# A change to a kernel

A Trainium2 kernel in Tile. Each change is traced through the code before it is run; then its result is given, and at the end why.

## The inputs

From the reference program:

~~~python
D_MODEL = 2048
BATCH = 1
SEQ = 256
DEPTH = 1
ATT_HEADS = 8
ATT_KV_HEADS = 2
HEAD_DIM = 128
IDX_HEADS = 8
IDX_DIM = 64
TOPK_MAX = 256
Q_BLOCK = 128
ROPE_THETA = 10000.0
ATT_SCALE = HEAD_DIM ** -0.5
IDX_SCALE = (IDX_HEADS * IDX_DIM) ** -0.5
HG_HEADS = 8
HG_KEY_DIM = 128
HG_VAL_DIM = 128
HG_CHUNK = 64
N_GROUPS = 4
EXPERTS_PER_GROUP = 8
N_EXPERTS = N_GROUPS * EXPERTS_PER_GROUP
EXPERT_FF = D_MODEL // 4
EPS = 1e-6
IN_SPLITS = (ATT_HEADS * HEAD_DIM, ATT_KV_HEADS * HEAD_DIM, ATT_KV_HEADS * HEAD_DIM,
             IDX_HEADS * IDX_DIM, IDX_DIM, IDX_HEADS,
             HG_HEADS * HG_KEY_DIM, HG_HEADS * HG_KEY_DIM, HG_HEADS * HG_VAL_DIM, HG_HEADS * HG_VAL_DIM,
             D_MODEL, D_MODEL)
IN_WIDTH = sum(IN_SPLITS)
kernel_name = 'hybrid_dsa_hgrn2_hmoe_block'
_first_inputs = setup_inputs
_narrow_inputs = setup_inputs
~~~

The reference program's inputs, by name, type and shape:

~~~text
x: float32 [1, 256, 2048]
c: float32 [1, 2048]
positions: int32 [1, 256]
w_ada: float32 [1, 2048, 12288]
b_ada: float32 [1, 12288]
g_norm1: float32 [1, 2048]
w_in: float32 [1, 2048, 10312]
g_head: float32 [1, 8, 128]
hg_lower_bounds: float32 [2, 1024]
w_attn_up: float32 [1, 1024, 2048]
w_hgrn_up: float32 [1, 1024, 2048]
w_out: float32 [1, 2048, 2048]
g_norm2: float32 [1, 2048]
w_router_group: float32 [1, 2048, 4]
b_router_group: float32 [1, 4]
w_router_expert: float32 [1, 2048, 32]
b_router_expert: float32 [1, 32]
w_exp_gate: float32 [1, 32, 2048, 512]
w_exp_up: float32 [1, 32, 2048, 512]
w_exp_down: float32 [1, 32, 512, 2048]
g_final: float32 [2048]
~~~

## The kernel

This version passes the check below. Parts that the changes do not touch are left out, as marked.

~~~python
from contextlib import ExitStack
import numpy as np
import concourse.bass as bass
from concourse import mybir
F32 = mybir.dt.float32
F32R = mybir.dt.float32r
I32 = mybir.dt.int32
AF = mybir.ActivationFunctionType
OP = mybir.AluOpType
AX = mybir.AxisListType
PSUM = bass.MemoryType.PSUM
D = 2048
S = 256
KT = D // 128
EPS = 1e-6
ATT_SCALE = 128 ** -0.5
IDX_SCALE = 512 ** -0.5
TOPK = 64
NEG = -1.0e30
LOWEST = -3.0e38
TAKEN = -3.3e38
C_HQ, C_HF, C_HI, C_HOG, C_GA, C_GH = 2120, 3144, 4168, 5192, 6216, 8264
N_EXP, CAP, FF = 32, 64, 512
FIRST_GROUPS = ((0, 2), (2, 2), (4, 4), (8, 4), (12, 4))
FIRST_DVE = (2, 3)
FIRST_HALVES = 1
FIRST_STEPS, PRODUCT_STEPS = 2, 1
ADA_SKIP = 6
ADA_MODES = "PPDDDDDDDDDDDDDD"
ADA_UNITS = []
for _b in range(0, 16, 2):
    _u = [(_b + i, q) for i in range(2) for q in range(4)]
    ADA_UNITS += _u if ADA_MODES[_b] == ADA_MODES[_b + 1] else sorted(_u, key=lambda x: x[1])
OUT_CHUNKS = tuple((512 * i, 512) for i in range(4))
GATE2_ROWS = ((), (), (0, 1), (2, 3))
FIRST_COLS = [(0, 512), (512, 512), (1024, 512), (1536, 292), (1828, 292), (2120, 512), (2632, 512),
              (C_HF, 512), (C_HI, 512), (C_HF + 512, 512), (C_HI + 512, 512)][:7 + 2 * FIRST_HALVES]
GATHERS = (2, 2) + (4,) * 7
DOWN_CHUNKS = OUT_CHUNKS
LAST_CHUNKS = DOWN_CHUNKS[:3] + ((1536, 256), (1792, 256))
R2, XG = 7, 22
def _two_pi():
    parts, rest = [], 2 * np.pi
    for _ in range(2):
        m, e = np.frexp(rest)
        p = float(np.ldexp(np.floor(m * 4096), e - 12))
        parts.append(p)
        rest -= p
    return parts + [float(np.float32(rest))]
TWO_PI = _two_pi()
K_ID, K_IOTA, K_KEEP = 0, 128, 192
K_U, K_V, K_SU, K_NC, K_INV, K_CH, K_N = 192, 320, 448, 576, 704, 800, 802
def constants():
    k = np.zeros((128, K_N), np.float32)
    i = np.arange(128)
    same = (i[:, None] // 64) == (i[None, :] // 64)
# ... lines 57 to 87 left out
PLACES = {}
# ... lines 89 to 92 left out
def packed(arrays):
    out = {n: np.empty(size, np.float32) for n, size in _end.items()}
    for (name, j, c, n), (_, off, shape) in PLACES.items():
        m = shape[1]
        w = arrays[name][0, 128 * j:128 * (j + m), c:c + n].reshape(m, 128, n)
        out[name][off:off + 128 * m * n] = w.transpose(1, 0, 2).reshape(-1)
    for name in ("w_exp_gate", "w_exp_up"):
        out[name] = np.ascontiguousarray(arrays[name][0].reshape(N_EXP, 4, 4, 128, FF).transpose(0, 1, 3, 2, 4))
    out["w_exp_down"] = np.ascontiguousarray(
        arrays["w_exp_down"][0].reshape(N_EXP, 4, 128, 4, 512).transpose(0, 3, 2, 1, 4))
    return out
class Block:
    def __init__(self, nc, tc, a):
        self.nc, self.tc, self.a = nc, tc, a
        with ExitStack() as ctx:
            self.ctx = ctx
            self.cst = ctx.enter_context(tc.tile_pool(name="cst", bufs=1))
            self.big = ctx.enter_context(tc.tile_pool(name="big", bufs=1))
            self.psum = ctx.enter_context(tc.tile_pool(name="ps", bufs=1, space=PSUM))
            self.n = 0
            self.sec = "a"
            with tc.tile_pool(name="dense", bufs=1, reuse_waits="tile") as self.dn:
# ... lines 115 to 120 left out
            with tc.tile_pool(name="moe", bufs=1, reuse_waits="tile") as self.moe:
                self.experts()
    def name(self, s):
        self.n += 1
        return f"{self.sec}_{s}{self.n}"
    def t8(self, shape, dt=F32):
        return self.big.tile(shape, dt, name=self.name("t8"), tag="t8", bufs=8)
    def t2(self, shape, dt=F32, tag="t2"):
        return self.dn.tile(shape, dt, name=self.name("t2"), tag=tag, bufs=25)
    def t1(self, shape, dt=F32):
        return self.dn.tile(shape, dt, name=self.name("t1"), tag="t1", bufs=6)
    def sm(self, shape, dt=F32):
        n = int(np.prod(shape[1:]))
        return self.dn.tile(shape, dt, name=self.name("sm"), tag="sm" if n <= 32 else "smm", bufs=40 if n <= 32 else 8)
    def keep(self, shape, dt=F32):
        return self.cst.tile(shape, dt, name=self.name("c"))
    def keepd(self, shape, dt=F32):
        return self.dn.tile(shape, dt, name=self.name("d"))
    def step(self, n=1):
        sec = self.sec
        for _ in range(n):
            while self.side:
                try:
                    next(self.side[0])
                    break
                except StopIteration:
                    self.side.pop(0)
        self.sec = sec
    def acc(self):
        return self.psum.tile([128, 512], F32, name=self.name("acc"), tag="acc", bufs=4)
    def misc(self):
        return self.psum.tile([128, 512], F32, name=self.name("ps"), tag="misc", bufs=3)
    def adabank(self):
        return self.psum.tile([128, 512], F32, name=self.name("ada"), tag="ada", bufs=1)
    def unit(self, key):
        array, off, shape = PLACES[key]
        t = self.big.tile(shape, F32, name=self.name("u"), tag="ring", bufs=4)
        n = int(np.prod(shape[1:]))
        self.nc.sync.dma_start(t.rearrange("p a b -> p (a b)"),
                               self.a[array][off:off + 128 * n].rearrange("(p n) -> p n", n=n))
        return t
    def rsqrt(self, v, n):
# ... lines 163 to 168 left out
        t, u = self.sm([128, 32]), self.sm([128, 32])
        for third in (True, False):
            nc.vector.tensor_mul(t[:, :n], y, v)
            nc.vector.tensor_mul(t[:, :n], t[:, :n], y)
            if third:
# ... lines 174 to 176 left out
                nc.vector.scalar_tensor_tensor(y, t[:, :n], 1.0, y, op0=OP.add, op1=OP.mult)
            else:
                nc.vector.tensor_scalar(t[:, :n], t[:, :n], -0.5, 1.5, op0=OP.mult, op1=OP.add)
                nc.vector.tensor_mul(y, y, t[:, :n])
        return y
    def mean_eps(self, ss, n):
        v = self.sm([128, 32])
        self.nc.vector.tensor_scalar(v[:, :ss.shape[-1]], ss, 1.0 / n, EPS, op0=OP.mult, op1=OP.add)
        return v[:, :ss.shape[-1]]
    def split_psum(self, ps, hi, lo, scale=1.0):
        nc = self.nc
        nc.scalar.activation(hi, ps, AF.Copy, scale=scale)
        if scale == 1.0:
            nc.vector.tensor_sub(lo, ps, hi.bitcast(F32))
        else:
            nc.vector.scalar_tensor_tensor(lo, ps, scale, hi.bitcast(F32), op0=OP.mult, op1=OP.subtract)
    def split_w(self, raw, n):
        nc = self.nc
        m = raw.shape[1]
        hi = self.dn.tile([128, m, n], F32R, name=self.name("wr"), tag="wr", bufs=3)
        lo = self.dn.tile([128, m, n], F32R, name=self.name("wl"), tag="wl", bufs=3)
        nc.scalar.activation(hi, raw, AF.Copy)
        nc.vector.tensor_sub(lo, raw, hi.bitcast(F32))
        return hi, lo
    def product(self, src, nk, c0, n, left, ps):
        nc = self.nc
        m = 1024 // n
        for u in range(nk // (2 * m)):
            raw = self.unit((src, 2 * m * u, c0, n))
            for q in range(2):
                hi, lo = self.split_w(raw[:, m * q:m * q + m, :], n)
                for jj in range(m):
                    j = m * (2 * u + q) + jj
# ... lines 210 to 214 left out
    def three(self, out, lr, ll, hi, lo, start, stop):
        mm = self.nc.tensor.matmul
        mm(out, lr, hi, start=start, stop=False)
        mm(out, lr, lo, start=False, stop=False)
        mm(out, ll, hi, start=False, stop=stop)
    def prepare(self):
# ... lines 221 to 225 left out
        crow = self.dn.tile([16, 128], F32, name="crow")
# ... lines 227 to 229 left out
        for t in range(2):
            x = self.t8([128, D])
            nc.sync.dma_start(x, a["x"][0, t * 128:(t + 1) * 128, :])
            self.xt.append(x)
        rows = self.dn.tile([128, 128], F32, name="rows")
# ... lines 235 to 238 left out
        grow = self.dn.tile([16, 128], F32, name="grow")
        q.dma_start(grow, a["g_final"].rearrange("(r f) -> r f", f=128))
        self.k, self.grow = k, grow
        self.ident = k[:, K_ID:K_ID + 128]
        self.U, self.V, self.SU, self.NC = [kd[:, i - K_KEEP:i - K_KEEP + 128] for i in (K_U, K_V, K_SU, K_NC)]
        self.inv = kd[:, K_INV - K_KEEP:K_INV - K_KEEP + 96]
# ... lines 245 to 251 left out
        ps = self.misc()
        nc.tensor.transpose(ps[:, :16], crow, self.ident[:16, :16])
        th = self.sm([128, 32])
        nc.scalar.activation(th[:, :16], ps[:, :16], AF.Tanh, scale=0.5)
        ca = self.keepd([128, 16])
        nc.vector.scalar_tensor_tensor(ca, th[:, :16], 1.0, ps[:, :16], op0=OP.add, op1=OP.mult)
# ... lines 258 to 267 left out
        ps = self.misc()
        nc.tensor.transpose(ps[:, :128], rows, self.ident)
        nc.vector.tensor_copy(cols, ps[:, :128])
        self.cols = cols
# ... lines 272 to 274 left out
    def first_norm(self):
        nc = self.nc
        self.yT = [self.t8([128, 8, 256]) for _ in range(2)]
        s1 = self.sm([128, 2])
        for t in range(2):
            ss = self.sm([128, 4])
            scr = self.misc()
            for c in range(4):
                nc.scalar.activation(scr, self.xt[t][:, c * 512:(c + 1) * 512], AF.Square, accum_out=ss[:, c:c + 1])
            nc.vector.tensor_reduce(s1[:, t:t + 1], ss, axis=AX.X, op=OP.add)
        r = self.rsqrt(self.mean_eps(s1, D), 2)
        for t in range(2):
            dg = self.t1([128, 128])
            nc.vector.tensor_scalar(dg, self.ident, r[:, t:t + 1], None, op0=OP.mult)
            for g in range(4):
# ... lines 290 to 314 left out
        ps = self.misc()
# ... lines 316 to 319 left out
        ps = self.misc()
# ... lines 321 to 323 left out
    def ada_columns(self, part, rhs):
        n, m = rhs.shape[-1], part.shape[-1] // 128
        ps = self.misc()
        for i in range(m):
            self.nc.tensor.matmul(ps[:, n * i:n * i + n], part[:, i * 128:(i + 1) * 128], rhs, start=True, stop=True)
        return ps[:, 0:m * n].rearrange("p (i r) -> p i r", r=n)
# ... lines 330 to 365 left out
    def gate_room(self, b):
        t = self.t2([128, 512])
        self.nc.gpsimd.memset(t, 0.0)
        c0 = (32 * 128, 80 * 128)[b // 12] + 512 * (b % 4)
        self.nc.gpsimd.dma_start(t[0:1, :], self.a["b_ada"][:, c0:c0 + 512])
        self.gates_in[b] = t
    def gate_rows(self, b, out):
        ps = self.misc()
        self.nc.tensor.matmul(ps, self.ones, self.gates_in[b], start=True, stop=True)
        self.nc.scalar.activation(out, ps, AF.Copy)
    def first_columns(self):
# ... lines 377 to 380 left out
        self.zi = [self.dn.tile([128, 584], F32, name=self.name("zi"), tag="zi", bufs=2) for _ in range(2)]
# ... lines 382 to 416 left out
        for g, (j0, nk) in enumerate(groups):
# ... lines 418 to 430 left out
            G = self.sm([128, nk, 2])
# ... lines 432 to 475 left out
    def forget(self, hh, z):
        nc = self.nc
        AB = []
# ... lines 479 to 484 left out
        A, B = AB
# ... lines 486 to 491 left out
    def left_h(self, j, t):
        s = slice(t * 128, (t + 1) * 128)
        return self.hr[j // 8][:, j % 8, s], self.hl[j // 8][:, j % 8, s]
# ... lines 495 to 534 left out
    def attention(self):
# ... lines 536 to 609 left out
        for t in range(2):
            nk = 128 * (t + 1)
            for g in range(2):
# ... lines 613 to 619 left out
                P = []
                for i2 in range(2):
# ... lines 622 to 628 left out
                    L = self.t2([128, 2, 256])
# ... lines 630 to 656 left out
    def dense_columns(self, c0):
        ps = [self.acc(), self.acc()]
        self.product("w_in", KT, c0, 512, self.left_h, ps)
        return ps
    def gate2(self, dst, ps, tmp):
        self.nc.scalar.activation(tmp, ps, AF.Tanh, scale=0.5)
        self.nc.vector.scalar_tensor_tensor(dst, tmp, 1.0, ps, op0=OP.add, op1=OP.mult)
    def middle_columns(self):
        self.sec = "hcol"
        nc, a = self.nc, self.a
        for hh in range(FIRST_HALVES, 2):
            self.forget(hh, self.dense_columns(C_HF + 512 * hh))
            ps = self.dense_columns(C_HI + 512 * hh)
            for t in range(2):
                v = self.t2([128, 512])
                nc.scalar.activation(v, ps[t], AF.Copy)
                self.v[t][hh] = v
        self.hog_columns()
# ... lines 675 to 677 left out
    def hog_columns(self):
        self.sec = "hog"
        nc, a = self.nc, self.a
        for hh in range(2):
            g = self.t2([128, 512])
            gh = a["g_head"].rearrange("o h v -> o (h v)")[:, hh * 512:(hh + 1) * 512]
            nc.gpsimd.dma_start(g, gh.to_broadcast([128, 512]))
            nc.vector.tensor_scalar(g, g, 0.5, None, op0=OP.mult)
            ps = self.dense_columns(C_HOG + 512 * hh)
# ... lines 687 to 691 left out
    def heads(self, x):
        return x.rearrange("p (h d) -> p h d", d=128)
    def hgrn(self):
# ... lines 695 to 699 left out
        for i in range(2):
            m = self.t2([128, 4, 128])
            nc.gpsimd.memset(m, 0.0)
            attm.append(m)
        self.yhT = [self.t8([128, 8, 256], F32R) for _ in range(2)]
        state = [None, None]
        late = []
        for hh in range(2):
            for t in range(2):
# ... lines 709 to 715 left out
                cum, rest, last = self.misc(), self.misc(), self.misc()
                mm(cum, self.U, lf, start=True, stop=True)
                mm(rest, self.V, lf, start=True, stop=True)
                for h in range(4):
                    mm(last[:, 2 * h:2 * h + 2], lf[:, h * 128:(h + 1) * 128], self.half, start=True, stop=True)
                qd, kd, ke = self.t2([128, 512]), self.t2([128, 512]), self.t2([128, 512])
                dec = self.sm([128, 4, 2])
                nc.scalar.activation(qd, cum, AF.Exp)
                nc.scalar.activation(kd, cum, AF.Exp, scale=-1.0)
                nc.scalar.activation(ke, rest, AF.Exp)
                nc.scalar.activation(dec, last[:, 0:8].rearrange("p (h c) -> p h c", c=2), AF.Exp)
# ... lines 727 to 731 left out
                T = []
                for src in (qd, kd):
                    ps = self.misc()
                    for h in range(4):
                        nc.tensor.transpose(ps[:, h * 128:(h + 1) * 128], src[:, h * 128:(h + 1) * 128], self.ident)
                    d = self.t2([128, 4, 128])
                    nc.scalar.activation(d, self.heads(ps), AF.Copy)
                    T.append(d)
                qdT, kdT = T
                ps = self.misc()
                for h in range(4):
                    mm(ps[:, h * 128:(h + 1) * 128], kdT[:, h, :], qdT[:, h, :], start=True, stop=True)
                am = attm[hh]
                nc.vector.copy_predicated(am, keepm[:, None, :].to_broadcast([128, 4, 128]), self.heads(ps))
                yield
                self.sec = "hgrn"
                o = self.misc()
                for h in range(4):
                    mm(o[:, h * 128:(h + 1) * 128], am[:, h, :], v[:, h * 128:(h + 1) * 128], start=h == 0,
                       stop=False, skip_group_check=True)
                for c in range(2):
                    rows = slice(64 * c, 64 * c + 64)
                    st = state[hh]
                    if st is not None:
                        for h in range(4):
                            mm(o[rows, h * 128:(h + 1) * 128], qdT[:, h, rows], st[:, h, :], start=False, stop=True,
                               skip_group_check=True)
                    if t == 1 and c == 1:
                        break
                    up = self.misc()
                    for h in range(4):
                        mm(up[:, h * 128:(h + 1) * 128], ke[rows, h * 128:(h + 1) * 128], v[rows, h * 128:(h + 1) * 128],
                           start=True, stop=True)
                    new = self.t2([128, 4, 128])
                    if st is None:
                        nc.vector.tensor_copy(new, self.heads(up))
                    else:
                        for h in range(4):
                            nc.vector.scalar_tensor_tensor(new[:, h, :], st[:, h, :], dec[:, h, c:c + 1],
# ... lines 771 to 774 left out
                on = self.t2([128, 4, 128])
                nc.scalar.activation(on, self.heads(o), AF.Copy)
                s2 = self.t1([128, 128])
                ss = self.sm([128, 4])
                for h in range(4):
                    nc.scalar.activation(s2, on[:, h, :], AF.Square, accum_out=ss[:, h:h + 1])
                r = self.rsqrt(self.mean_eps(ss, 128), 4)
                late.append((t, hh, on, r))
                yield
        for t, hh, on, r in late:
# ... lines 785 to 791 left out
            for h in range(4):
                nc.tensor.transpose(ps[:, h * 128:(h + 1) * 128], on[:, h, :], self.ident)
            s = slice(t * 128, (t + 1) * 128)
            self.split_psum(self.heads(ps), self.yhT[0][:, 4 * hh:4 * hh + 4, s], self.yhT[1][:, 4 * hh:4 * hh + 4, s])
            yield
    def spread(self, col, ps):
        nc = self.nc
        dg = self.t2([128, 512])
        for i in range(4):
            nc.vector.tensor_scalar(dg[:, i * 128:(i + 1) * 128], self.ident, col[:, i:i + 1], None, op0=OP.mult)
        nc.tensor.matmul(ps, self.ones, dg, start=True, stop=True)
    def gates(self):
        self.sec = "gate"
        self.sig = [[None] * 8 for _ in range(2)]
        for c in range(8):
            ps = self.dense_columns(C_GA + 512 * c)
            for t in range(2):
                g = self.t2([128, 512])
                self.nc.scalar.activation(g, ps[t], AF.Tanh, scale=0.5)
                self.sig[t][c] = g
    def left_of(self, pair):
        def left(j, t):
            s = slice(t * 128, (t + 1) * 128)
            return pair[0][:, j, s], pair[1][:, j, s]
        return left
    def left_m(self, j, t):
        s = slice(t * 128, (t + 1) * 128)
        return self.mT[j // 8][0][:, j % 8, s], self.mT[j // 8][1][:, j % 8, s]
    def merge(self):
        self.sec = "up"
        nc, a = self.nc, self.a
        self.sec = "up"
        self.mT = [[self.t8([128, 8, 256], F32R) for _ in range(2)] for _ in range(2)]
        for c in range(4):
            for k, (w, left) in enumerate((("w_attn_up", self.yaT), ("w_hgrn_up", self.yhT))):
# ... lines 827 to 831 left out
            for t in range(2):
# ... lines 833 to 835 left out
                for i in range(4):
                    nc.tensor.transpose(ps[:, i * 128:(i + 1) * 128], m[:, i * 128:(i + 1) * 128], self.ident)
                s = slice(t * 128, (t + 1) * 128)
                g, j = c // 2, 4 * (c % 2)
                self.split_psum(self.heads(ps), self.mT[g][0][:, j:j + 4, s], self.mT[g][1][:, j:j + 4, s], scale=0.5)
    def router_weights(self):
        nc, a = self.nc, self.a
        q = nc.sync
        wr = self.keepd([128, KT, 36])
        q.dma_start(wr[:, :, 0:4], a["w_router_group"][0].rearrange("(j p) e -> p j e", p=128))
        q.dma_start(wr[:, :, 4:36], a["w_router_expert"][0].rearrange("(j p) e -> p j e", p=128))
        br = self.keepd([128, 36])
        q.dma_start(br[:, 0:4], a["b_router_group"].to_broadcast([128, 4]))
        q.dma_start(br[:, 4:36], a["b_router_expert"].to_broadcast([128, 32]))
        self.wr, self.br = wr, br
        self.rev = self.keepd([128, 8])
        nc.vector.tensor_scalar(self.rev, self.k[:, K_IOTA:K_IOTA + 8], -1.0, 8.0, op0=OP.mult, op1=OP.add)
    def router_bias(self):
        nc = self.nc
        sh2, G2 = self.mod["sh2"], self.mod["sc2"]
        nc.vector.tensor_mul(G2, G2, self.cols[:, 112:128])
        tr = self.sm([128, 36])
        nc.vector.tensor_scalar(tr, self.wr[:, 0, :], sh2[:, 0:1], None, op0=OP.mult)
        for j in range(1, KT):
            nc.vector.scalar_tensor_tensor(tr, self.wr[:, j, :], sh2[:, j:j + 1], tr, op0=OP.mult, op1=OP.add)
        ps = self.misc()
        nc.tensor.matmul(ps[:, 0:36], self.ones, tr, start=True, stop=True)
        nc.vector.tensor_add(self.br, self.br, ps[:, 0:36])
        nc.vector.tensor_mul(self.wr, self.wr, G2[:, :, None].to_broadcast([128, KT, 36]))
    def project(self):
        self.sec = "out"
        nc, a = self.nc, self.a
        self.router_bias()
        self.x2 = [self.t8([128, D]) for _ in range(2)]
        self.gt2 = self.t8([128, D])
        chunks = OUT_CHUNKS
        ss = [self.sm([128, len(chunks)]) for _ in range(2)]
        rt = self.misc()
        for c, (c0, n) in enumerate(chunks):
            s = slice(c0, c0 + n)
            if c0 % 512 == 0:
                gt = self.t2([128, 512])
# ... lines 878 to 880 left out
            for i in GATE2_ROWS[c]:
                self.gate_rows(12 + i, self.gt2[:, 512 * i:512 * i + 512])
            x2 = []
            for t in range(2):
                x = self.t2([128, n])
                nc.gpsimd.dma_start(x, a["x"][0, t * 128:(t + 1) * 128, s])
                x2.append(self.x2[t][:, s])
                nc.vector.tensor_mul(x2[t], ps[t][:, :n], gt[:, c0 % 512:c0 % 512 + n])
                nc.vector.tensor_add(x2[t], x2[t], x)
                scr = self.t2([128, n])
                nc.scalar.activation(scr, x2[t], AF.Square, accum_out=ss[t][:, c:c + 1])
            for t in range(2):
                tp = self.misc()
                for i in range(n // 128):
                    nc.tensor.transpose(tp[:, i * 128:(i + 1) * 128], x2[t][:, i * 128:(i + 1) * 128], self.ident)
                xT = self.t2([128, n])
                if t:
                    nc.vector.tensor_copy(xT, tp[:, :n])
                else:
                    nc.scalar.activation(xT, tp[:, :n], AF.Copy)
                for i in range(n // 128):
                    nc.tensor.matmul(rt[:, 64 * t:64 * t + 36], xT[:, i * 128:(i + 1) * 128], self.wr[:, c0 // 128 + i, :],
                                     start=c == 0 and i == 0 and t == 0, stop=c == len(chunks) - 1 and i == n // 128 - 1,
                                     skip_group_check=True)
        rstd = self.keep([128, 2])
        v = self.sm([128, 2])
        for t in range(2):
            nc.vector.tensor_reduce(v[:, t:t + 1], ss[t], axis=AX.X, op=OP.add)
        r = self.rsqrt(self.mean_eps(v, D), 2)
        nc.vector.tensor_copy(rstd, r)
        self.rstd = rstd
        assert self.ada_i == 64
        self.route(rt)
    def route(self, rt):
        self.sec = "route"
        nc = self.nc
        V = nc.vector
        T = lambda n, m: self.sm([128, n, m])
        g, e = T(2, 4), T(8, 8)
        for t in range(2):
            for out, c0, n in ((e[:, 4 * t:4 * t + 4, :].rearrange("p g e -> p (g e)"), 4, 32), (g[:, t, :], 0, 4)):
                V.scalar_tensor_tensor(out, rt[:, 64 * t + c0:64 * t + c0 + n], self.rstd[:, t:t + 1], self.br[:, c0:c0 + n],
                                       op0=OP.mult, op1=OP.add)
        def first(v, r, n):
            mx, eq, m = T(r, 1), T(r, n), T(r, 1)
            V.tensor_reduce(mx, v, axis=AX.X, op=OP.max)
            V.tensor_tensor(eq, v, mx.to_broadcast([128, r, n]), op=OP.is_equal)
            V.tensor_mul(eq, eq, self.rev[:, None, 0:n].to_broadcast([128, r, n]))
            V.tensor_reduce(m, eq, axis=AX.X, op=OP.max)
            V.tensor_tensor(eq, eq, m.to_broadcast([128, r, n]), op=OP.is_equal)
            return mx, eq
        m1, o1 = first(e, 8, 8)
        gmax, og = first(g, 2, 4)
        e2 = T(8, 8)
        V.scalar_tensor_tensor(e2, o1, LOWEST, e, op0=OP.mult, op1=OP.add)
        eg = T(2, 4)
        V.tensor_sub(eg, g, gmax.to_broadcast([128, 2, 4]))
        nc.scalar.activation(eg, eg, AF.Exp)
        m2, o2 = first(e2, 8, 8)
        pg = T(2, 1)
        V.tensor_reduce(pg, eg, axis=AX.X, op=OP.add)
# ... lines 942 to 944 left out
        comb8 = self.comb.rearrange("p t (g e) -> p (t g) e", e=8)
        og1 = og.rearrange("p t g -> p (t g)")[:, :, None].to_broadcast([128, 8, 8])
        V.tensor_add(sel8, o1, o2)
        V.tensor_mul(sel8, sel8, og1)
# ... lines 949 to 952 left out
        V.tensor_scalar(den, ex, 1.0, None, op0=OP.add)
        d24 = den.rearrange("p (t g) o -> p t (g o)", t=2)
        V.tensor_mul(d24, d24, pg.to_broadcast([128, 2, 4]))
        V.reciprocal(den, den)
        V.tensor_mul(d24, d24, og)
        V.tensor_mul(comb8, o2, ex.to_broadcast([128, 8, 8]))
        V.tensor_add(comb8, comb8, o1)
        V.tensor_mul(comb8, comb8, den.to_broadcast([128, 8, 8]))
        pos = self.misc()
        su = self.SU
        nc.tensor.matmul(pos[:, 0:32], su, sel[:, 0, :], start=True, stop=True)
        nc.tensor.matmul(pos[:, 32:64], su, sel[:, 1, :], start=False, stop=False, skip_group_check=True)
        nc.tensor.matmul(pos[:, 32:64], self.ones, sel[:, 0, :], start=False, stop=True, skip_group_check=True)
        self.pos = self.keep([128, 2, 32])
        V.scalar_tensor_tensor(self.pos, pos[:, 0:64].rearrange("p (t e) -> p t e", t=2), 1.0, sel, op0=OP.add, op1=OP.mult)
        V.tensor_scalar(self.pos, self.pos, -1.0, None, op0=OP.add)
        self.over = self.keep([128, 2, 32])
        V.tensor_scalar(self.over, self.pos, float(CAP) - 0.5, None, op0=OP.is_gt)
        cnt = self.sm([128, 1])
        V.tensor_reduce(cnt, self.over.rearrange("p t e -> p (t e)"), axis=AX.X, op=OP.add)
        V.tensor_mul(self.over, self.over, self.comb)
        ps = self.misc()
        nc.tensor.matmul(ps[:, 0:1], self.ones, cnt, start=True, stop=True)
        self.flag = self.keep([128, 1], I32)
        V.tensor_copy(self.flag, ps[:, 0:1])
    def room(self, shape):
        tag, pool = self.ring_order[self.ring_i % len(self.ring_order)]
        self.ring_i += 1
        bufs = {"ring": 4, "t8": 8, "ring2": R2}[tag]
        return pool.tile(shape, F32, name=self.name("u"), tag=tag, bufs=bufs)
    def slot(self, src, shape):
        t = self.room(shape)
        if shape[2] == 512:
            self.nc.sync.dma_start(t.rearrange("p j f -> p (j f)"), src.rearrange("p j f -> p (j f)"))
        else:
            self.nc.sync.dma_start(t, src)
        return t
    def mt(self, shape, tag, bufs):
        return self.moe.tile(shape, F32, name=self.name(tag), tag=tag, bufs=bufs)
    def experts(self):
        self.sec = "moe"
        nc, a = self.nc, self.a
        V = nc.vector
        mm = nc.tensor.matmul
        self.ring_i = 0
        self.ring_order = [("ring", self.big)] * 4 + [("t8", self.big)] * 3 + [("ring2", self.moe)] * R2
        self.z = [self.t8([128, D]) for _ in range(2)]
        gt2 = self.gt2
        iota = self.k[:, K_IOTA:K_IOTA + CAP]
        wg, wu, wd = a["w_exp_gate"], a["w_exp_up"], a["w_exp_down"]
        waiting = None
        for g4, ge in enumerate(GATHERS):
            first = sum(GATHERS[:g4])
            P = []
            for t in range(2):
                p = self.mt([128, ge, CAP], "P", 4)
                for i in range(ge):
                    e = first + i
                    V.tensor_scalar(p[:, i, :], iota, self.pos[:, t, e:e + 1], self.rstd[:, t:t + 1], op0=OP.is_equal, op1=OP.mult)
                P.append(p.rearrange("p e s -> p (e s)"))
            xg = []
            if g4:
                self.gather(P, xg, KT)
            for pr in range(ge // 2):
                e0 = first + 2 * pr
                gT = []
                for i in range(2):
                    e = e0 + i
                    sl = slice((2 * pr + i) * CAP, (2 * pr + i + 1) * CAP)
                    gu = self.acc()
                    for u in range(4):
                        wgu = [self.slot(w[e, u], [128, 4, FF]) for w in (wg, wu)]
                        self.gather(P, xg, 4 * u + 4)
                        for jj in range(4):
                            j = 4 * u + jj
                            for k in range(2):
                                mm(gu[64 * k:64 * k + 64, :], xg[j][:, sl], wgu[k][:, jj, :], start=j == 0, stop=j == KT - 1,
                                   skip_group_check=True)
                    gs = self.mt([128, FF], "gu", 2)
                    V.tensor_copy(gs, gu)
                    ps = self.misc()
                    for f in range(4):
                        nc.tensor.transpose(ps[:, f * 128:(f + 1) * 128], gs[:, f * 128:(f + 1) * 128], self.ident)
                    v = ps.rearrange("p (f s) -> p f s", f=4)
                    si = self.mt([128, 4, CAP], "si", 2)
                    nc.scalar.activation(si, v[:, :, 0:CAP], AF.Silu)
                    h = self.mt([128, 4, CAP], "hT", 4)
                    V.tensor_mul(h, si, v[:, :, CAP:2 * CAP])
                    gT.append(h)
                ps = self.misc()
                for t in range(2):
                    p = self.mt([128, 2, CAP], "Pc", 4)
                    for i in range(2):
                        V.tensor_scalar(p[:, i, :], iota, self.pos[:, t, e0 + i:e0 + i + 1], self.comb[:, t, e0 + i:e0 + i + 1],
                                        op0=OP.is_equal, op1=OP.mult)
                    nc.tensor.transpose(ps[:, t * 128:(t + 1) * 128], p.rearrange("p e s -> p (e s)"), self.ident)
                sc = self.mt([128, 256], "S", 2)
                nc.scalar.activation(sc, ps[:, 0:256], AF.Copy)
                if e0 == N_EXP - 2:
                    self.prepare_finish()
                last = e0 == N_EXP - 2
                for c0, n in LAST_CHUNKS if last else DOWN_CHUNKS:
                    s = slice(c0, c0 + n)
                    wdd = [self.slot(wd[e0 + i, c0 // 512, :, :, c0 % 512:c0 % 512 + n], [128, 4, n]) for i in range(2)]
                    yp = self.acc()
                    for f in range(4):
                        for i in range(2):
                            mm(yp[64 * i:64 * i + 64, :n], gT[i][:, f, :], wdd[i][:, f, :], start=f == 0, stop=f == 3,
                               skip_group_check=True)
                    ys = self.mt([128, n], "ys", 4)
                    V.tensor_mul(ys, yp[:, :n], gt2[:, s])
                    if waiting:
                        self.scatter(*waiting)
                    waiting = (sc, ys, c0, n, e0)
                if last:
                    self.scatter(*waiting)
        self.overflow(wg, wu, wd, gt2)
        self.finish()
    def overflow(self, wg, wu, wd, gt2):
        nc, tc = self.nc, self.tc
        V = nc.vector
        mm = nc.tensor.matmul
        n = nc.values_load(self.flag[0:1, 0:1], min_val=0, max_val=2 * S)
        with tc.If(n > 0):
            P = []
            for t in range(2):
                p = self.mt([128, 2, 128], "P", 4)
                V.memset(p, 0.0)
                V.tensor_scalar(p[:, t, :], self.ident, self.rstd[:, t:t + 1], None, op0=OP.mult)
                P.append(p.rearrange("p e s -> p (e s)"))
            self.ring_i, self.ring_order = 0, [("ring", self.big)] * 2
            room = [self.room([128, 8, 256]) for _ in range(2)]
            self.ring_i, self.ring_order = 0, [("ring2", self.moe)] * R2
            xg = self.gather(P, [], KT, [room[j // 8][:, j % 8, :] for j in range(KT)])
            with tc.For_i(0, N_EXP, 1) as e:
                pg = [self.acc(), self.acc()]
                pu = [self.acc(), self.acc()]
                one = bass.ds(e, 1)
                for u in range(4):
                    wgu = [self.slot(w[one, u].rearrange("o p j f -> p (o j) f"), [128, 4, FF]) for w in (wg, wu)]
                    for jj in range(4):
                        j = 4 * u + jj
                        for t in range(2):
                            for k, ps in ((0, pg), (1, pu)):
                                mm(ps[t], xg[j][:, t * 128:(t + 1) * 128], wgu[k][:, jj, :], start=j == 0, stop=j == KT - 1)
                hT = []
                for t in range(2):
                    h = self.mt([128, FF], "ys", 4)
                    nc.scalar.activation(h, pg[t], AF.Silu)
                    V.tensor_mul(h, h, pu[t])
                    ps = self.misc()
                    for f in range(4):
                        nc.tensor.transpose(ps[:, f * 128:(f + 1) * 128], h[:, f * 128:(f + 1) * 128], self.ident)
                    x = self.mt([128, FF], "gu", 2)
                    V.tensor_copy(x, ps)
                    hT.append(x)
                for c in range(4):
                    s = slice(512 * c, 512 * c + 512)
                    w = self.slot(wd[one, c].rearrange("o p j d -> p (o j) d"), [128, 4, 512])
                    for t in range(2):
                        ps = self.misc()
                        for f in range(4):
                            mm(ps, hT[t][:, f * 128:(f + 1) * 128], w[:, f, :], start=f == 0, stop=f == 3)
                        y = self.mt([128, 512], "ys", 4)
                        V.tensor_mul(y, ps, gt2[:, s])
                        z = self.z[t][:, s]
                        V.scalar_tensor_tensor(z, y, self.over[:, t, one], z, op0=OP.mult, op1=OP.add)
            for c0, n in LAST_CHUNKS:
                self.scale_columns(c0, n)
    def gather(self, P, xg, upto, room=None):
        nc = self.nc
        n = P[0].shape[-1]
        while len(xg) < upto:
            j = len(xg)
            ps = self.misc()
            for t in range(2):
                nc.tensor.matmul(ps[:, 0:n], self.x2[t][:, j * 128:(j + 1) * 128], P[t], start=t == 0, stop=t == 1)
            x = room[j] if room else self.mt([128, n], "xg", XG)
            nc.scalar.activation(x, ps[:, 0:n], AF.Identity, scale=self.mod["sc2"][:, j:j + 1], bias=self.mod["sh2"][:, j:j + 1])
            xg.append(x)
        return xg
    def scatter(self, sc, ys, c0, n, e0):
        s = slice(c0, c0 + n)
        for t in range(2):
            ps = self.misc()
            self.nc.tensor.matmul(ps[:, :n], sc[:, t * 128:(t + 1) * 128], ys, start=True, stop=True)
            self.nc.vector.tensor_add(self.z[t][:, s], (self.z if e0 else self.x2)[t][:, s], ps[:, :n])
        if e0 == N_EXP - 2:
            self.scale_columns(c0, n)
    def rows_of(self, col):
        dg = self.mt([128, 512], "ys", 4)
        for i in range(4):
            self.nc.vector.tensor_scalar(dg[:, i * 128:(i + 1) * 128], self.ident, col[:, i:i + 1], None, op0=OP.mult)
        ps = self.acc()
        self.nc.tensor.matmul(ps, self.ones, dg, start=True, stop=True)
        return ps
    def prepare_finish(self):
        nc = self.nc
        self.zg = [self.t8([128, D]) for _ in range(2)]
        self.ring_i, self.ring_order = 0, [("ring", self.big)] * 4 + [("ring2", self.moe)] * R2
        self.ss = [self.mt([128, len(LAST_CHUNKS)], "ss", 2) for _ in range(2)]
        self.gf = []
        for c in range(4):
            ps = self.rows_of(self.gfin[:, 4 * c:4 * c + 4])
            for i in range(2):
                x = self.mt([128, 256], "xg", XG)
                nc.scalar.activation(x, ps[:, 256 * i:256 * i + 256], AF.Copy)
                self.gf.append(x)
    def scale_columns(self, c0, n):
        nc = self.nc
        c = [c for c, _ in LAST_CHUNKS].index(c0)
        for t in range(2):
            scr = self.mt([128, n], "ys", 4)
            nc.scalar.activation(scr, self.z[t][:, c0:c0 + n], AF.Square, accum_out=self.ss[t][:, c:c + 1])
        for t in range(2):
            for b in range(c0, c0 + n, 256):
                nc.vector.tensor_mul(self.zg[t][:, b:b + 256], self.z[t][:, b:b + 256], self.gf[b // 256])
    def finish(self):
        self.sec = "fin"
        nc, a = self.nc, self.a
        V = nc.vector
        v = self.mt([128, 2], "s2", 2)
        for t in range(2):
            V.tensor_reduce(v[:, t:t + 1], self.ss[t], axis=AX.X, op=OP.add)
        self.sm = lambda shape, dt=F32: self.moe.tile(shape, dt, name=self.name("sm"), tag="sm", bufs=8)
        r = self.rsqrt(self.mean_eps(v, D), 2)
        for c in range(4):
            s = slice(512 * c, 512 * c + 512)
            nc.scalar.activation(self.zg[0][:, s], self.zg[0][:, s], AF.Copy, scale=r[:, 0:1])
            V.tensor_scalar(self.zg[1][:, s], self.zg[1][:, s], r[:, 1:2], None, op0=OP.mult)
            for t in range(2):
                nc.sync.dma_start(a["out"][0, t * 128:(t + 1) * 128, s], self.zg[t][:, s])
def body(nc, tc, a):
    Block(nc, tc, a)
_INS = ["x", "c", "positions", "w_ada", "b_ada", "g_norm1", "w_in", "g_head", "hg_lower_bounds", "w_attn_up", "w_hgrn_up",
        "w_out", "g_norm2", "w_router_group", "b_router_group", "w_router_expert", "b_router_expert",
        "w_exp_gate", "w_exp_up", "w_exp_down", "g_final"]
def kernel(**inputs):
    import concourse.bacc as bacc
    import concourse.tile as tile
    from concourse.bass_utils import run_bass_kernel_spmd
    nc = bacc.Bacc("TRN2", target_bir_lowering=False, num_devices=1)
# ... lines 1195 to 1197 left out
    a = {n: nc.dram_tensor(n, v.shape, mybir.dt.from_np(v.dtype), kind="ExternalInput").ap() for n, v in arrays.items()}
    a["out"] = nc.dram_tensor("out", (1, S, D), F32, kind="ExternalOutput").ap()
    with tile.TileContext(nc) as tc:
        body(nc, tc, a)
    r = run_bass_kernel_spmd(nc, [arrays], core_ids=[0])
    return r.results[0]["out"]
~~~

## The check

Each version is built for the chip and then run in the instruction-level simulator with its race detector on. The run must end, and the outputs must be finite and agree with the reference within bounds. A version can fail by a data race, a semaphore race, a deadlock, NaN or inf, wrong values, a read of memory that it has not written, or a refusal by the build. The simulator fills memory that was never written with NaN and refuses most reads of bytes that still belong to an earlier tile. Tile gives a tile its slot at its first write; tiles of one tag take their slots in the order in which the code first writes them, while other ready work may be reordered; a deadlock over slots is found when the kernel is built.

## Change 1, to the kernel above

~~~diff
--- before.py
+++ after.py
@@ -38,7 +38,7 @@
 GATHERS = (2, 2) + (4,) * 7
 DOWN_CHUNKS = OUT_CHUNKS
 LAST_CHUNKS = DOWN_CHUNKS[:3] + ((1536, 256), (1792, 256))
-R2, XG = 7, 22
+R2, XG = 8, 14
 def _two_pi():
     parts, rest = [], 2 * np.pi
     for _ in range(2):
@@ -910,6 +910,11 @@
         nc.vector.tensor_copy(rstd, r)
         self.rstd = rstd
         assert self.ada_i == 64
+        self.xs = [[self.t8([128, D], F32R) for _ in range(2)] for _ in range(2)]
+        for c in range(4):
+            for t in range(2):
+                s = slice(512 * c, 512 * c + 512)
+                nc.scalar.activation(self.xs[t][0][:, s], self.x2[t][:, s], AF.Copy, scale=rstd[:, t:t + 1])
         self.route(rt)
     def route(self, rt):
         self.sec = "route"
@@ -975,6 +980,11 @@
         nc.tensor.matmul(ps[:, 0:1], self.ones, cnt, start=True, stop=True)
         self.flag = self.keep([128, 1], I32)
         V.tensor_copy(self.flag, ps[:, 0:1])
+        for c in range(4):
+            for t in range(2):
+                s = slice(512 * c, 512 * c + 512)
+                V.scalar_tensor_tensor(self.xs[t][1][:, s], self.x2[t][:, s], self.rstd[:, t:t + 1],
+                                       self.xs[t][0][:, s].bitcast(F32), op0=OP.mult, op1=OP.subtract)
     def room(self, shape):
         tag, pool = self.ring_order[self.ring_i % len(self.ring_order)]
         self.ring_i += 1
@@ -987,16 +997,16 @@
         else:
             self.nc.sync.dma_start(t, src)
         return t
-    def mt(self, shape, tag, bufs):
-        return self.moe.tile(shape, F32, name=self.name(tag), tag=tag, bufs=bufs)
+    def mt(self, shape, tag, bufs, dt=F32):
+        return self.moe.tile(shape, dt, name=self.name(tag), tag=tag, bufs=bufs)
     def experts(self):
         self.sec = "moe"
         nc, a = self.nc, self.a
         V = nc.vector
         mm = nc.tensor.matmul
         self.ring_i = 0
-        self.ring_order = [("ring", self.big)] * 4 + [("t8", self.big)] * 3 + [("ring2", self.moe)] * R2
-        self.z = [self.t8([128, D]) for _ in range(2)]
+        self.ring_order = [("ring", self.big)] * 4 + [("t8", self.big)] * 1 + [("ring2", self.moe)] * R2
+        self.z = self.x2
         gt2 = self.gt2
         iota = self.k[:, K_IOTA:K_IOTA + CAP]
         wg, wu, wd = a["w_exp_gate"], a["w_exp_up"], a["w_exp_down"]
@@ -1005,10 +1015,10 @@
             first = sum(GATHERS[:g4])
             P = []
             for t in range(2):
-                p = self.mt([128, ge, CAP], "P", 4)
+                p = self.mt([128, ge, CAP], "P", 4, F32R)
                 for i in range(ge):
                     e = first + i
-                    V.tensor_scalar(p[:, i, :], iota, self.pos[:, t, e:e + 1], self.rstd[:, t:t + 1], op0=OP.is_equal, op1=OP.mult)
+                    V.tensor_scalar(p[:, i, :], iota, self.pos[:, t, e:e + 1], None, op0=OP.is_equal)
                 P.append(p.rearrange("p e s -> p (e s)"))
             xg = []
             if g4:
@@ -1046,8 +1056,11 @@
                         V.tensor_scalar(p[:, i, :], iota, self.pos[:, t, e0 + i:e0 + i + 1], self.comb[:, t, e0 + i:e0 + i + 1],
                                         op0=OP.is_equal, op1=OP.mult)
                     nc.tensor.transpose(ps[:, t * 128:(t + 1) * 128], p.rearrange("p e s -> p (e s)"), self.ident)
-                sc = self.mt([128, 256], "S", 2)
-                nc.scalar.activation(sc, ps[:, 0:256], AF.Copy)
+                sc = self.mt([128, 256], "S", 2, F32R)
+                V.tensor_scalar(sc, ps[:, 0:256], 0.0, None, op0=OP.is_gt)
+                scr = self.mt([128, 256], "Sw", 2)
+                cw = self.mt([128, 1], "cw", 2)
+                nc.scalar.activation(scr, ps[:, 0:256], AF.Copy, accum_out=cw)
                 if e0 == N_EXP - 2:
                     self.prepare_finish()
                 last = e0 == N_EXP - 2
@@ -1059,8 +1072,11 @@
                         for i in range(2):
                             mm(yp[64 * i:64 * i + 64, :n], gT[i][:, f, :], wdd[i][:, f, :], start=f == 0, stop=f == 3,
                                skip_group_check=True)
-                    ys = self.mt([128, n], "ys", 4)
-                    V.tensor_mul(ys, yp[:, :n], gt2[:, s])
+                    raw = self.mt([128, n], "ys", 2)
+                    V.scalar_tensor_tensor(raw, yp[:, :n], cw, gt2[:, s], op0=OP.mult, op1=OP.mult)
+                    ys = [self.mt([128, n], "yp", 4, F32R) for _ in range(2)]
+                    nc.scalar.activation(ys[0], raw, AF.Copy)
+                    V.tensor_sub(ys[1], raw, ys[0].bitcast(F32))
                     if waiting:
                         self.scatter(*waiting)
                     waiting = (sc, ys, c0, n, e0)
@@ -1076,9 +1092,9 @@
         with tc.If(n > 0):
             P = []
             for t in range(2):
-                p = self.mt([128, 2, 128], "P", 4)
-                V.memset(p, 0.0)
-                V.tensor_scalar(p[:, t, :], self.ident, self.rstd[:, t:t + 1], None, op0=OP.mult)
+                p = self.mt([128, 2, 128], "P", 4, F32R)
+                V.tensor_scalar(p, self.ident[:, None, :].to_broadcast([128, 2, 128]), 0.0, None, op0=OP.mult)
+                V.tensor_copy(p[:, t, :], self.ident)
                 P.append(p.rearrange("p e s -> p (e s)"))
             self.ring_i, self.ring_order = 0, [("ring", self.big)] * 2
             room = [self.room([128, 8, 256]) for _ in range(2)]
@@ -1097,7 +1113,7 @@
                                 mm(ps[t], xg[j][:, t * 128:(t + 1) * 128], wgu[k][:, jj, :], start=j == 0, stop=j == KT - 1)
                 hT = []
                 for t in range(2):
-                    h = self.mt([128, FF], "ys", 4)
+                    h = self.mt([128, FF], "ys", 2)
                     nc.scalar.activation(h, pg[t], AF.Silu)
                     V.tensor_mul(h, h, pu[t])
                     ps = self.misc()
@@ -1113,7 +1129,7 @@
                         ps = self.misc()
                         for f in range(4):
                             mm(ps, hT[t][:, f * 128:(f + 1) * 128], w[:, f, :], start=f == 0, stop=f == 3)
-                        y = self.mt([128, 512], "ys", 4)
+                        y = self.mt([128, 512], "ys", 2)
                         V.tensor_mul(y, ps, gt2[:, s])
                         z = self.z[t][:, s]
                         V.scalar_tensor_tensor(z, y, self.over[:, t, one], z, op0=OP.mult, op1=OP.add)
@@ -1126,7 +1142,9 @@
             j = len(xg)
             ps = self.misc()
             for t in range(2):
-                nc.tensor.matmul(ps[:, 0:n], self.x2[t][:, j * 128:(j + 1) * 128], P[t], start=t == 0, stop=t == 1)
+                for i in range(2):
+                    nc.tensor.matmul(ps[:, 0:n], self.xs[t][i][:, j * 128:(j + 1) * 128], P[t], start=t == 0 and i == 0,
+                                     stop=t == 1 and i == 1)
             x = room[j] if room else self.mt([128, n], "xg", XG)
             nc.scalar.activation(x, ps[:, 0:n], AF.Identity, scale=self.mod["sc2"][:, j:j + 1], bias=self.mod["sh2"][:, j:j + 1])
             xg.append(x)
@@ -1135,12 +1153,13 @@
         s = slice(c0, c0 + n)
         for t in range(2):
             ps = self.misc()
-            self.nc.tensor.matmul(ps[:, :n], sc[:, t * 128:(t + 1) * 128], ys, start=True, stop=True)
-            self.nc.vector.tensor_add(self.z[t][:, s], (self.z if e0 else self.x2)[t][:, s], ps[:, :n])
+            for i in range(2):
+                self.nc.tensor.matmul(ps[:, :n], sc[:, t * 128:(t + 1) * 128], ys[i], start=i == 0, stop=i == 1)
+            self.nc.vector.tensor_add(self.z[t][:, s], self.z[t][:, s], ps[:, :n])
         if e0 == N_EXP - 2:
             self.scale_columns(c0, n)
     def rows_of(self, col):
-        dg = self.mt([128, 512], "ys", 4)
+        dg = self.mt([128, 512], "ys", 2)
         for i in range(4):
             self.nc.vector.tensor_scalar(dg[:, i * 128:(i + 1) * 128], self.ident, col[:, i:i + 1], None, op0=OP.mult)
         ps = self.acc()
@@ -1148,8 +1167,8 @@
         return ps
     def prepare_finish(self):
         nc = self.nc
-        self.zg = [self.t8([128, D]) for _ in range(2)]
-        self.ring_i, self.ring_order = 0, [("ring", self.big)] * 4 + [("ring2", self.moe)] * R2
+        self.zg = [self.moe.tile([128, D], F32, name=self.name("zg"), tag="ring2", bufs=R2) for _ in range(2)]
+        self.ring_i, self.ring_order = 0, [("ring", self.big)] * 4 + [("ring2", self.moe)] * (R2 - 2)
         self.ss = [self.mt([128, len(LAST_CHUNKS)], "ss", 2) for _ in range(2)]
         self.gf = []
         for c in range(4):
@@ -1162,7 +1181,7 @@
         nc = self.nc
         c = [c for c, _ in LAST_CHUNKS].index(c0)
         for t in range(2):
-            scr = self.mt([128, n], "ys", 4)
+            scr = self.mt([128, n], "ys", 2)
             nc.scalar.activation(scr, self.z[t][:, c0:c0 + n], AF.Square, accum_out=self.ss[t][:, c:c + 1])
         for t in range(2):
             for b in range(c0, c0 + n, 256):
~~~

### Trace

1. The diff, hunk by hunk.
- `R2, XG = 8, 14`: ring2 goes from 7 to 8 slots, xg from 22 to 14.
- `project`: four F32R t8 tiles `xs`. ScalarE writes the high halves from x2 and rstd.
- `route`: VectorE writes the low halves.
- `mt` takes a dtype.
- `experts`: ring order 4 ring + 1 t8 + 8 ring2; `self.z = self.x2`.
- P is an F32R 0/1 mask. S is an F32R mask from `is_gt`. New tags Sw and cw.
- ys has 2 slots; yp is new, with 4 F32R slots.
- `overflow`: P is built by multiply and copy; ys has 2 slots.
- `gather` and `scatter`: two matmuls per half.
- `rows_of`, `scale_columns`: ys 2. `prepare_finish`: zg moves to ring2, and the ring order uses R2 - 2.

2. t8 slots. At the end of `project` the printed holders are mT (4), x2 (2) and gt2 (1), so seven of eight. The four xs tiles take the free slot and three mT slots. The mT readers are the out products, which precede the rstd that the xs writes need. Then x2 2 + gt2 1 + xs 4 + one ring t8 = 8, which closes this at exactly eight.

3. Is x2 overwritten while still needed as input? `scatter` now adds into `self.z[t]`, which is x2. `gather` reads `self.xs`, and so does the overflow gather, so the in-place sum damages no later gather. The xs low half reads x2 before the first scatter, and Tile orders that write after this read.

4. Values. xs high + low rebuilds x2·rstd, and P has lost its rstd factor, so the product is unchanged. The S mask is `ps > 0`, and the comb weight of a chosen expert is positive. A slot holds at most one token in each expert's 64 rows, so the accumulator `cw` over 256 columns is that token's weight. An empty slot gives cw 0, so its ys row is 0. Scaling ys by cw and then scattering with a 0/1 mask gives the old sum.

5. Operand rules. `V.scalar_tensor_tensor(raw, yp[:, :n], cw, gt2[:, s], ...)` has one PSUM tensor, one SBUF tensor and a pointer scalar. The Trainium skill's PSUM page allows VectorE at most one PSUM tensor input, so this is legal. The gather group runs start at t=0,i=0 and stop at t=1,i=1, one group per misc bank. Scatter is start i=0, stop i=1. Every F32R matmul operand is written through an F32R tile by VectorE or ScalarE. No fault here.

6. zg in ring2: each is [128, 2048], 8 KiB, which equals the [128, 4, 512] weight slot. Their first writes come in `scale_columns` for the first last-pair chunk. Of the ten last down slots, four are ring and six ring2, and 6 + 2 = 8. The overflow loop then has six free ring2 slots for pairs consumed in turn. This closes.

7. xg: is 14 enough? `gather(P, xg, KT)` makes sixteen tiles for a group, KT = 16, each first written in j order. For a four-expert group, `xg[j][:, sl]` is read by all four experts, so xg[0] is released only after the fourth expert's j=0 matmul. Slots 0 to 13 fill with j=0..13, and the activation for j=14 has to wait for xg[0].

8. Could reordering save it? With a two-expert group, expert 1's j=0 matmul is ready: its weights are ring allocations 9 and 10 of 13 and a second acc bank is free. So xg[0] could be released early, and groups 0 and 1 do not certainly lock.

9. Group 2 has ge = 4. Expert 2's `gu` acc tile comes after the four `yp` tiles of pair 0 in acc order. Those need gT, which needs gu complete over j=0..15, hence xg[14]. xg[14] needs xg[0] free, which needs experts 2 and 3. The cycle is closed: activation for xg[14] → release of xg[0] → expert 2 and 3 matmuls → acc order behind yp → gT → xg[14]. The old 22 exceeded 16. This is a build-time deadlock, if the build reaches scheduling that far.

10. Space comes before that, so the total is needed. moe tags per partition in KiB: ring2 8×8 = 64; xg 14×1 = 14; P 4×1 = 4; gu 2×2 = 4; si 2×1 = 2; hT 4×1 = 4; Pc 4×0.5 = 2; S 2×1 = 2; Sw 2×1 = 2; ys 2×2 = 4; yp 4×2 = 8. The sum is 110 KiB = 112640 bytes. The finishing `sm` tag, 8 × 128 bytes, adds 1024. cw, ss and s2 add 2 × 32 each, 192. So moe is 113856 bytes.

11. big holds t8 8 × 8192 and ring 4 × 8192 = 98304. The sum is 212160.

12. cst must outlive dn, so it holds at least pos, over and comb (256 each) and k with the identity and iota columns (192 × 4 = 768): 1536 bytes. That gives 213696, before rstd, flag, ones, the modulation columns and gfin (about 0.7 KiB more, some of whose allocation lines are left out).

13. The limit by the Trainium skill's SBUF page is 224 − 16 ≈ 208 KiB, that is 212992 bytes. The new total is over by at least 704 bytes. Before the change moe was 104 KiB plus the same small tags, so the total was about 6 KiB lower, near 203.4 KiB, which fits. The growth is ring2 +8, xg −8, ys −4, yp +8, Sw +2 = +6 KiB.

14. Weighing. Two faults appear. The pool total exceeds usable SBUF on the printed sizes, and xg has 14 slots for 16 simultaneously live tiles, a cycle at the first four-expert group. Both show at build. The moe pool must be placed before its group 2 instructions are scheduled, so the space refusal is expected first. The margin is thin and the limit is given as approximate; should the pools fit, the deadlock follows for certain. Forecast: the build refuses for lack of space, with deadlock the close alternative.

Verdict before the run: the build refuses it (chance of passing: 2 in 100).

### Result

The version was refused by the build.

~~~text
ValueError: Not enough space for pool "moe" with 111.1875 kb per partition, max_allocated=0 in MemoryType.SB. There was 109.09375 kb per partition left
  Pool allocated at kernel.py:121
  line 1220, in kernel: body(nc, tc, a)
  line 1205, in body: Block(nc, tc, a)
  line 107, in __init__: with ExitStack() as ctx:
~~~

## Trying a fix

Steps 10 to 13 found this: their 113856 bytes for "moe" are the message's 111.1875 kb, against 109.09375 kb left. The repair must free over 2.09375 kb; lifting XG to at least KT = 16 ends step 9's cycle, and one ring2 slot pays for both.

~~~diff
--- before.py
+++ after.py
@@ -39,5 +39,5 @@
 DOWN_CHUNKS = OUT_CHUNKS
 LAST_CHUNKS = DOWN_CHUNKS[:3] + ((1536, 256), (1792, 256))
-R2, XG = 8, 14
+R2, XG = 7, 18
 def _two_pi():
     parts, rest = [], 2 * np.pi
~~~

The pool becomes 111.1875 - 8 + 4 = 107.1875 kb, below 109.09375. Eighteen xg slots hold all sixteen tiles of a group, so the cycle behind xg[14] cannot form. At the end zg takes two ring2 slots and five weights the others, with the tenth down slot back in ring, whose first tile is used by then. The remaining risk is an unseen fault in the F32R masks, in the overflow branch or over t8 slots; nothing printed shows one. Chance of passing: 84 in 100.

The patched version deadlocked.

~~~text
DeadlockException: Deadlock detected!
Tile moe_u2760_11890 (needed by I-11874, BassTileLoopBlock from kernel.py::1103) is waiting for a slot of tag 'ring2' of pool 'moe' (bufs=7); only 2 of that tag's slots are held (by moe_zg2664_11528, moe_zg2665_11529), but this control-flow block can't start until as many are free as its body uses.
If the tiles on a line above must be live at the same time, raise bufs= for their tag or give some of them another tag.
  line 1219, in kernel: with tile.TileContext(nc) as tc:
~~~

### A second try, on top of the first

The first fault is gone: the pools now fit, and xg no longer locks. A fault that it hid now shows, and the first forecast overlooked it. The message says that the For_i block of `overflow` waits for "ring2" slots while only the two zg tiles hold any. The loop body makes twelve ring2 tiles, eight from wgu and four from wd, so it evidently counts on all seven slots. The block cannot start until those are free, but `finish` reads zg after it. Eight slots would very likely lock as well; step 6's six turning slots do not suffice. The line of the change that put zg in tag "ring2" set this off. A repair must keep long-lived tiles out of that tag. One t8 slot is free once `prepare_finish` drops t8 from the ring order; the other zg gets its own tag here, paid for by one ring2 slot.

~~~diff
--- before.py
+++ after.py
@@ -39,5 +39,5 @@
 DOWN_CHUNKS = OUT_CHUNKS
 LAST_CHUNKS = DOWN_CHUNKS[:3] + ((1536, 256), (1792, 256))
-R2, XG = 7, 18
+R2, XG = 6, 18
 def _two_pi():
     parts, rest = [], 2 * np.pi
@@ -1168,6 +1168,6 @@
     def prepare_finish(self):
         nc = self.nc
-        self.zg = [self.moe.tile([128, D], F32, name=self.name("zg"), tag="ring2", bufs=R2) for _ in range(2)]
-        self.ring_i, self.ring_order = 0, [("ring", self.big)] * 4 + [("ring2", self.moe)] * (R2 - 2)
+        self.zg = [self.t8([128, D]), self.mt([128, D], "zg", 1)]
+        self.ring_i, self.ring_order = 0, [("ring", self.big)] * 4 + [("ring2", self.moe)] * R2
         self.ss = [self.mt([128, len(LAST_CHUNKS)], "ss", 2) for _ in range(2)]
         self.gf = []
~~~

No ring2 tile outlives the last down products, so all six slots are free for the loop. The t8 count at the end is x2 2, gt2 1, xs 4 and zg 1, exactly eight, and the loop makes no t8 tile. The moe pool stays at 107.1875 kb: six ring2 slots and one zg slot replace seven. The ten last down slots match four ring and six ring2. What remains is the untested run itself: the values and races of the new masks. Chance of passing: 86 in 100.

The patched version passed the check.

The run confirms that the pools fit and that the loop's deadlock is gone; a chip was not tried. The patch cures both faults for the check. It gives up ring2's added slot and one of the original seven, and keeps only one zg tile out of t8. Both zg tiles in a tag of their own, with five ring2 slots, would take the same space. Freeing exactly the shortfall would also fit, so "must free over 2.09375 kb" is slightly too strict. So is the second try's "must keep long-lived tiles out of that tag": the loop's weights could take another tag instead, if the space for it is found. The first forecast's "nothing printed shows one" was false: the printed zg tiles outlive the loop.

## Why change 1 failed

The rule is in the first message: a pool must fit in what the others leave. With seven ring2 slots and 22 xg slots, moe asked for 107648 bytes before the change. The growth of 6208 bytes set off the refusal.

The first try's message gives the second rule, here for the tiles that the body itself makes: a control-flow block cannot start until as many slots of a tag are free as its body uses. A tile of that tag written before the block and read after it holds its slot throughout, so the body's turning use of the others does not help. Before the change zg lay in t8, of which the loop makes no tile, so ring2 was wholly free when the loop began.

The trace's fault over xg, 14 slots against `KT` = 16 tiles, was never run alone; both tries had 18.

On a chip. The build refuses this version, so no program exists and nothing reaches a chip.

The trace in hindsight. Step 10 decided it: its 113856 bytes is the message's 111.1875 KiB.

Step 13's "= +6 KiB" and "the same small tags" leave out the new cw, 64 bytes; the growth is 6208 bytes. Its "at least 704 bytes" holds against the true 2144, but steps 11 to 13 rest on a lower bound for cst, whose lines are partly left out, and on an approximate limit. Step 12's "about 0.7 KiB more" does not agree with the message under step 13's limit: 212992 bytes less the 111712 left (109.09375 KiB) and big's 98304 leaves 2976 bytes, 1440 above step 12's 1536. On that limit the total before the change was about 204.0 KiB, not step 13's "near 203.4 KiB"; either the estimate or the limit is off, and the version before still fits.

Step 6's "This closes" did not hold for the overflow loop. It weighed ring2 slots used in turn, while the block has to find its whole count free before it starts. With seven slots and two held by zg, the first try deadlocked there. The failing version itself never reached that point, and its eight slots were not run with enough space.

The result settles the thin margin of step 14: the pools do not fit. The deadlock of steps 7 to 9 stays open, not run; its counts, 14 slots and 16 tiles, agree with the code.

To carry over. When a change adds slots or tags to a pool, or enlarges a tag's tiles, sum every tag as slots times padded largest tile, small tags included, and compare with what the other pools leave; savings elsewhere may not cover it. When it moves a long-lived tile into a tag of which a control-flow block makes tiles, check that the slots still free at the block's start are at least as many as those tiles use.
